# Forward pass of a small transformer with stick-breaking attention and experts

A Trainium2 kernel in raw Bass, and a series of changes to it. Each change is traced through the code, then its result is given.

The kernel streams most weights as `UNIT`-wide blocks into a ring of `RAW` slots; the Activation engine makes `w_hi`, the Vector engine makes the remainder `w_lo`, and the Tensor engine multiplies with three matmuls per product in `mm3`. Activations are turned through PSUM and split in the same way into `act_hi` and `act_lo`. One large SBUF tensor, `arena`, is cut into regions by column constants, and each stage (stick-breaking attention, pooling, feed-forward, two further attentions, expert lookup with top-k) lays its own buffers over it. Each engine runs its own program, and only explicit semaphores order them, with `Tally` keeping the value that most waits need, also inside runtime loops. In `stick_breaking` the head pairs rotate through the eight PSUM banks, two banks a pair, while Activation, Vector and GpSimd pass `ln`, `soft`, `stay` and `logw` along.

## The inputs

The reference program's inputs, by name, type and shape:

~~~text
x: float32 [1, 256, 1024]
p: float32 [2, 1, 256, 256]
norm_ffn1: float32 [2, 1024]
w_ffn1_gu: float32 [2, 1024, 5632]
w_ffn1_down: float32 [2, 2816, 1024]
norm_mix: float32 [2, 1024]
w_qkv: float32 [1, 1024, 3072]
q_norm: float32 [1, 64]
k_norm: float32 [1, 64]
w_o: float32 [1, 1024, 1024]
w_pool_in: float32 [1, 1024, 1024]
w_pool_grp: float32 [1, 4, 256, 256]
pool_scale: float32 [1, 1024]
norm_ffn2: float32 [2, 1024]
w_ffn2_gu: float32 [2, 1024, 5632]
w_ffn2_down: float32 [2, 2816, 1024]
norm_ple: float32 [2, 1024]
w_ple_gate: float32 [2, 1024, 1024]
w_ple_proj: float32 [2, 256, 1024]
mla_w_in_2: float32 [1, 1024, 704]
mla_q_norm_2: float32 [1, 384]
mla_kv_norm_2: float32 [1, 256]
mla_w_uq_2: float32 [1, 384, 8, 192]
mla_w_ukv_2: float32 [1, 256, 8, 256]
mla_w_o_2: float32 [1, 1024, 1024]
dsa_w_in_2: float32 [1, 1024, 3656]
dsa_w_o_2: float32 [1, 1024, 1024]
peer_w_q_2: float32 [2, 1024, 2048]
peer_sub_keys_2: float32 [2, 2, 8, 128, 128]
peer_w_down_2: float32 [2, 16384, 1024]
peer_w_up_2: float32 [2, 16384, 1024]
ln_gain_2: float32 [2, 2, 1024]
ln_bias_2: float32 [2, 2, 1024]
~~~

## The kernel

This version passes the check below. Parts that the changes do not touch are left out, as marked.

~~~python
import numpy as np
from contextlib import ExitStack, contextmanager
import concourse.bass as bass
from concourse import mybir
F32 = mybir.dt.float32
F32R = mybir.dt.float32r
U32 = mybir.dt.uint32
ALU = mybir.AluOpType
ACT = mybir.ActivationFunctionType
AX_X = mybir.AxisListType.X
P = 128
D = 1024
T = 256
TB = T // P
KD = D // P
DEPTH = 2
D_FF = 2816
FC = D_FF // P
HEADS, HD = 16, 64
WINDOWS = (2, 4, 8, 16)
EPS, LN_EPS = 1e-6, 1e-5
ALPHA = (2 * DEPTH) ** 0.25
Q_RANK, KV_RANK, ROPE = 384, 256, 64
H2 = 8
IDX = 64
TOPK = min(256, T // 4)
NK = 128
K16 = 16
UNIT = 1024
RAW, SPLIT = 6, 4
PAIR = 384
NEG = -1e30
TAKEN = -3e38
TURN = 12
RING = 6
HOT = 4
IDENT, IOTA, HALF, ONE, QG, KG, G_MLA = 0, 128, 256, 257, 258, 259, 260
G_NORM = 265
G_LN = G_NORM + 8 * KD
N_CONST = G_LN + 2 * DEPTH * 2 * KD
ARENA = NK * T
A_Q, A_K, A_V, A_QT, A_KT = 0, 2048, 4096, 6144, 8192
A_STAY, A_LOGW = 10240, 16384
A_TMP, A_SOFT, A_LN = 22528, 24064, 25600
A_STICKC = 27136
A_FFN = 24576
A_XN, A_SQ = 28672, 30720
A_POOLC, A_SCALE = 10240, 12288
M_C, M_QR, M_ROT, M_QRT, M_KRD, M_KRT, M_RA, M_RB, M_SM, M_PT, M_ROPE = (
    0, 2048, 3072, 10240, 11264, 11520, 12288, 13312, 16384, 19456, 27136)
S_I, S_IROT, S_IT, S_KID, S_KIT, S_RA, S_RB, S_SM, S_PT, S_QROT, S_KROT, S_IDX, S_ROPE, S_RELU, S_W, S_SEL = (
    12288, 13568, 10240, 11264, 11520, 14592, 16640, 18688, 21760, 24832, 18688, 26880, 27648, 30720,
    31488, 32256)
E_Q, E_SK, E_S = 0, 4096, 28672
X_P0, X_P1, X_CA, X_CB, X_I1, X_I2, X_G, X_EQ = 0, 256, 512, 768, 1024, 1280, 1536, 1792
STICK_COLS, ROPE_COLS = PAIR + 2 * P, 768
def unit_plan():
    ffn = 3 * FC
    plan = []
    for i in range(DEPTH):
        plan += [("ffn", ffn)]
        plan += [("qkv", 3 * KD), ("wo", KD)] if i == 0 else [("pool", KD), ("grp", 2)]
        plan += [("ffn", ffn), ("gate", KD), ("ple", 3)]
    plan += [("mla_in", KD), ("mla_qr", 2), ("mla_qn", 3), ("mla_kn", 2), ("mla_v", 2), ("mla_o", KD)]
    plan += [("peer_q", 16), ("down", NK), ("up", NK)]
    plan += [("dsa_in", 4 * KD), ("dsa_o", KD)]
    plan += [("peer_q", 16), ("down", NK), ("up", NK)]
    return plan
PAIRS_A_TURN = 2
TOPK_TURNS = TB * H2 // PAIRS_A_TURN
POOL_HOT, ACT_HOT = 2, 2
TOPK_STEPS = 17
KEPT_MLA = 3 + 1 + DEPTH + 1
N_UNITS = sum(n for _, n in unit_plan()) + SPLIT
N_UNITS += N_UNITS % RAW
class Tally:
    def __init__(self, eng, start=()):
        self.eng, self.at, self.step, self.i = eng, dict(start), {}, None
    def value(self, sem):
        v = self.at.get(sem.name, 0)
        return v if self.i is None else v + self.step.get(sem.name, 0) * self.i
    def after(self, sem, n=1):
        self.at[sem.name] = self.at.get(sem.name, 0) + n
        return self.value(sem)
    skip = after
    @contextmanager
    def loop(self, turns, steps):
        base = dict(self.at)
        self.step = {s.name: n for s, n in steps}
        with self.eng.Fori(0, turns) as i:
            self.i = i
            yield i
        for name in set(self.at) | set(self.step):
            grew = self.at.get(name, 0) - base.get(name, 0)
            assert grew == self.step.get(name, 0), (name, grew, self.step.get(name, 0))
            self.at[name] = base.get(name, 0) + grew * turns
        self.i, self.step = None, {}
def program(nc, stream, x_in_dram, consts, stickc, poolc, scalec, ropec, lnc, subkeys, out):
    with ExitStack() as ctx:
# ... lines 100 to 102 left out
        arena = ctx.enter_context(nc.sbuf_tensor("arena", [P, ARENA], F32))
        first_hot = ctx.enter_context(nc.sbuf_tensor("first_hot", [P, HOT, 4, NK], F32))
        second_hot = ctx.enter_context(nc.sbuf_tensor("second_hot", [P, HOT, 4, NK], F32))
        raw = ctx.enter_context(nc.sbuf_tensor("raw", [P, RAW, UNIT], F32))
        def in_place(name, shape, offset):
            return nc.alloc_sbuf_tensor_at(name, shape, F32R, offset=offset)
# ... lines 109 to 113 left out
        def sb(name, shape, dt=F32):
            return ctx.enter_context(nc.sbuf_tensor(name, shape, dt))
        def sem(name):
            return ctx.enter_context(nc.semaphore(name))
# ... lines 118 to 127 left out
        ps = ctx.enter_context(nc.psum_tensor("ps", [P, 8, 512], F32))
# ... lines 129 to 191 left out
        def area(at, n):
            return arena[:, at:at + n]
        def tok(at, n):
            return area(at, TB * n).rearrange("p (b n) -> p b n", b=TB)
        def blk(at, n, w=T):
            return area(at, n * w).rearrange("p (k t) -> p k t", k=n)
        def acc(s, n=D):
            return ps[:, 4 * s:4 * s + 4, :].rearrange("p (b h) c -> p b (h c)", b=TB)[:, :, 0:n]
# ... lines 200 to 208 left out
        N_PAIRS = HEADS // 2
# ... lines 210 to 212 left out
        def _(sp):
# ... lines 214 to 216 left out
            with sp.Fori(1, N_UNITS // RAW) as i:
                for s in range(RAW):
                    sp.wait_ge(unit_used, i * RAW + (s - RAW + 1))
                    sp.dma_start(raw[:, s, :], stream[i * RAW + s]).then_inc(landed[s], 16)
            sp.wait_ge(x_ready, TB * (4 * DEPTH + 2 * DEPTH))
            sp.dma_start(out.rearrange("(b p) d -> p b d", b=TB), x[:, :, :]).then_inc(out_done, 16)
            sp.wait_ge(out_done, 16)
        @block.gpsimd
        def _(pool):
            t = Tally(pool)
            pool.dma_start(cst[:, :], consts).then_inc(consts_in, 16)
            pool.wait_ge(consts_in, 16)
            def power(src, dst, n):
                pool.wait_ge(var_ready, t.after(var_ready))
                pool.tensor_tensor(small[:, dst:dst + n], small[:, src:src + n],
                                   cst[:, HALF:HALF + 1].broadcast_to([P, n]), ALU.pow).then_inc(rstd_ready, 1)
            def norm():
                for b in range(TB):
                    power(b, 16 + b, 1)
            def x_changed():
                pool.wait_ge(x_ready, t.after(x_ready, TB))
            def stick_breaking():
                m = area(A_STICKC, PAIR).unsqueeze(1).broadcast_to([P, 2, PAIR])
                soft = blk(A_SOFT, 4, PAIR)
                for p in range(N_PAIRS):
                    pool.wait_ge(soft_done, t.after(soft_done))
                    pool.tensor_tensor(stay[:, 2 * p:2 * p + 2, :], soft[:, 2 * (p % 2):2 * (p % 2) + 2, :], m,
                                       ALU.mult).then_inc(stay_ready, 1)
                for p in range(N_PAIRS):
                    pool.wait_ge(w_exp, t.after(w_exp))
                    w = logw[:, 2 * p:2 * p + 2, :]
                    pool.tensor_tensor(w, w, m, ALU.mult).then_inc(w_ready, 1)
            for i in range(DEPTH):
                norm()
                x_changed()
                if i == 0:
                    pool.dma_start(area(A_STICKC, STICK_COLS), stickc).then_inc(stick_in, 16)
                else:
                    pool.dma_start(area(A_POOLC, 2048), poolc).then_inc(pool_in, 16)
                    pool.dma_start(area(A_SCALE, D), scalec).then_inc(pool_in, 16)
                norm()
                if i == 0:
                    power(32, 64, 32)
                    power(32, 64, 32)
                    pool.wait_ge(stick_in, t.after(stick_in, 16))
                    stick_breaking()
                x_changed()
                norm()
                x_changed()
                norm()
                x_changed()
            for i in range(DEPTH):
                at = M_ROPE if i == 0 else S_ROPE
                pool.dma_start(area(at, ROPE_COLS), ropec).then_inc(rope_in, 16)
                pool.dma_start(pad[:, :], lnc[2 * i]).then_inc(ln_in, 16)
                if i == 0:
                    power(0, 16, 4)
                norm()
                x_changed()
                pool.dma_start(area(E_SK, 2048), subkeys[i]).then_inc(subkeys_in, 16)
                pool.wait_ge(hot_ready, t.after(hot_ready, 3))
                def one_hots(q, s):
                    first = small[:, 80 + 4 * s:80 + 4 * s + POOL_HOT]
                    pool.tensor_copy(first, hot[:, 0, bass.ds(q * 4, POOL_HOT)]).then_inc(pool_step, 1)
                    pool.wait_ge(pool_step, t.after(pool_step))
                    pool.sem_inc(pool_past, 1)
                    for j in range(POOL_HOT):
                        ins = pool.tensor_scalar(first_hot[:, s, j, :], iota, first[:, j:j + 1], None, ALU.is_equal)
                    ins.then_inc(hot1_done, 1)
                for s in range(HOT):
                    one_hots(s, s)
                with t.loop(T // (4 * HOT) - 1, [(gates_done, HOT), (pool_step, HOT)]) as n:
                    for s in range(HOT):
                        pool.wait_ge(gates_done, t.after(gates_done))
                        one_hots(n * HOT + (HOT + s), s)
                t.skip(gates_done, HOT)
                pool.wait_ge(gates_used, t.after(gates_used, T // 4))
                pool.dma_start(pad[:, :], lnc[2 * i + 1]).then_inc(ln_in, 16)
                norm()
                x_changed()
        @block.scalar
        def _(act):
            t = Tally(act, {unit_used.name: -SPLIT})
            units = [0]
            def step(ins):
                ins.then_inc(act_step, 1)
                act.wait_ge(act_step, t.after(act_step))
            def split(n=1):
                for _ in range(n):
                    u = units[0]
                    units[0] += 1
                    act.wait_ge(landed[u % RAW], t.after(landed[u % RAW], 16))
                    free = t.after(unit_used)
                    if u >= SPLIT:
                        act.wait_ge(unit_used, free)
                    act.activation(w_hi[:, u % SPLIT, :], raw[:, u % RAW, :], ACT.Copy).then_inc(hi_done, 1)
            def unit_steps(n):
                return [(landed[s], 16 * n // RAW) for s in range(RAW)] + [(unit_used, n)]
            def looped_split(turns, n):
                with t.loop(turns, unit_steps(n)):
                    split(n)
            def squares(pending=0, first=False):
                for b in range(TB):
                    if first:
                        act.wait_ge(x_in, 16)
                    else:
                        act.wait_ge(x_ready, t.after(x_ready))
                    act.activation(sq[:, b, :], x[:, b, :], ACT.Square,
                                   accum_out=small[:, 8 + b:9 + b]).then_inc(stat_ready, 1)
                    if b < pending:
                        split()
            def turned_high(gain=None, banks=4):
                for b in range(banks):
                    act.wait_ge(turned, t.after(turned))
# ... lines 331 to 336 left out
                    ins.then_inc(turned_hi, 1)
            def turned_ln(n):
                for b in range(4):
                    act.wait_ge(turned, t.after(turned))
                    for k in (2 * b, 2 * b + 1):
                        g = G_LN + 2 * KD * n + k
                        ins = act.activation(xT[:, k, :], ps[:, 4 + b, (k % 2) * T:(k % 2) * T + T], ACT.Identity,
                                             scale=cst[:, g:g + 1], bias=cst[:, g + KD:g + KD + 1])
                    step(ins)
                    act.activation(act_hi[:, 2 * b:2 * b + 2, :], xT[:, 2 * b:2 * b + 2, :],
                                   ACT.Copy).then_inc(turned_hi, 1)
            def keep_turned(dst, banks, gain=1.0):
                for n, b in enumerate(banks):
                    act.wait_ge(turned, t.after(turned))
                    act.activation(dst[:, 512 * n:512 * n + 512], ps[:, b, :], ACT.Copy,
                                   scale=gain).then_inc(turned_kept, 1)
            def product_done():
                act.wait_ge(unit_used, t.value(unit_used))
            def keep_acc(dst, s, n=D, func=ACT.Copy):
# ... lines 356 to 358 left out
                ins.then_inc(acc_kept, 1)
            def norm(g, pending=0, first=False):
                squares(pending, first)
                turned_high(G_NORM + KD * g)
            def ffn():
                def chunk(s, units_after=1):
                    act.wait_ge(unit_used, t.value(unit_used) + units_after)
                    act.activation(silu[:, s, :], ps[:, 4 + s, 0:T], ACT.Silu).then_inc(silu_done, 1)
                    split()
                    act.wait_ge(h_ready, t.after(h_ready))
                    act.activation(h_hi[:, s, :], prod[:, s, :], ACT.Copy).then_inc(h_hi_ready, 1)
                    split(2)
                chunk(0, 2)
                with t.loop(5, [(h_ready, 4)] + unit_steps(12)):
                    for j in range(4):
                        chunk((j + 1) % 2)
                chunk(1)
            def stick_breaking():
                tmp, ln = blk(A_TMP, 4, PAIR), blk(A_LN, 4, PAIR)
                for p in range(N_PAIRS):
                    act.wait_ge(z_done, t.after(z_done))
                    z = ps[:, 2 * (p % 4):2 * (p % 4) + 2, 0:PAIR]
                    m = tmp[:, 2 * (p % 2):2 * (p % 2) + 2, :]
                    step(act.activation(m, z, ACT.Abs))
                    step(act.activation(m, m, ACT.Exp, scale=-1.0))
                    if p >= 2:
                        act.wait_ge(z_used, t.after(z_used))
                    act.activation(ln[:, 2 * (p % 2):2 * (p % 2) + 2, :], m, ACT.Ln,
                                   bias=cst[:, ONE:ONE + 1]).then_inc(ln_done, 1)
                t.skip(z_used, 2)
                for p in range(N_PAIRS + 1):
                    if p < N_PAIRS:
                        act.wait_ge(c_used, t.after(c_used))
                        w = logw[:, 2 * p:2 * p + 2, :]
                        act.activation(w, w, ACT.Exp).then_inc(w_exp, 1)
                    if p >= 1:
                        heads_high(p - 1, 4 + (p - 1) % 4)
            def heads_high(k, bank):
                act.wait_ge(o_done, t.after(o_done))
                act.activation(act_hi[:, k, :], ps[:, bank, 0:T], ACT.Copy).then_inc(o_hi, 1)
            def attention(sm_at, pt_at):
                sm, pT = blk(sm_at, H2, PAIR), blk(pt_at, H2, PAIR)
                for n in range(H2 + 2):
                    if n < H2:
                        act.wait_ge(max_ready, t.after(max_ready))
                        for b, (lo, hi) in enumerate(((0, P), (P, PAIR))):
                            ins = act.activation(sm[:, n, lo:hi], sm[:, n, lo:hi], ACT.Exp,
                                                 bias=stats[:, 2 * n + b:2 * n + b + 1],
                                                 accum_out=stats[:, 16 + 2 * n + b:17 + 2 * n + b])
                        ins.then_inc(e_done, 1)
                    if 1 <= n <= H2:
                        act.wait_ge(p_turned, t.after(p_turned))
                        act.activation(pT[:, n - 1, :], ps[:, 4 + (n - 1) % 2, 0:PAIR], ACT.Copy).then_inc(p_kept, 1)
                    if n >= 2:
                        heads_high(n - 2, 6 + n % 2)
            def layer_norm():
                for b in range(TB):
                    act.wait_ge(mean_ready, t.after(mean_ready))
                    act.activation(sq[:, b, :], x[:, b, :], ACT.Square,
                                   bias=small[:, 12 + b:13 + b],
                                   accum_out=small[:, 10 + b:11 + b]).then_inc(stat_ready, 1)
            for i in range(DEPTH):
                if i == 0:
# ... lines 422 to 550 left out
                def one_hots(q, s):
                    for j in range(ACT_HOT):
                        d = near[:, ACT_HOT * s + j, :]
                        ins = act.activation(d, iota, ACT.Abs, bias=hot[:, 1, bass.ds(q * 4 + (4 - ACT_HOT + j), 1)],
                                             scale=-1.0)
                    step(ins)
                    for j in range(ACT_HOT):
                        at = q * 4 + (4 - ACT_HOT + j)
                        ins = act.activation(second_hot[:, s, 4 - ACT_HOT + j, :], near[:, ACT_HOT * s + j, :], ACT.Relu,
                                             bias=hot[:, 2, bass.ds(at, 1)], scale=hot[:, 3, bass.ds(at, 1)])
                    ins.then_inc(hot3_done, 1)
# ... lines 562 to 584 left out
        def _(dve):
            t = Tally(dve)
            units = [0]
            def step(ins):
                ins.then_inc(dve_step, 1)
                dve.wait_ge(dve_step, t.after(dve_step))
            def split(n=1):
                for _ in range(n):
                    u = units[0]
                    units[0] += 1
                    dve.wait_ge(hi_done, t.after(hi_done))
                    dve.tensor_tensor(w_lo[:, u % RAW, :], raw[:, u % RAW, :],
                                      w_hi[:, u % SPLIT, :].bitcast(F32), ALU.subtract).then_inc(lo_done, 1)
# ... lines 598 to 603 left out
            def turned_low(gain=None):
                for b in range(4):
                    dve.wait_ge(turned_hi, t.after(turned_hi))
                    if gain is None:
                        ins = dve.tensor_tensor(act_lo[:, 2 * b:2 * b + 2, :].rearrange("p k t -> p (k t)"),
                                                ps[:, 4 + b, :],
                                                act_hi[:, 2 * b:2 * b + 2, :].rearrange("p k t -> p (k t)").bitcast(F32),
                                                ALU.subtract)
                    else:
                        for k in (2 * b, 2 * b + 1):
                            ins = low_with_gain(k, ps[:, 4 + b, (k % 2) * T:(k % 2) * T + T], gain)
                    ins.then_inc(act_ready, 1)
# ... lines 616 to 618 left out
            def turned_ln():
                for b in range(4):
                    dve.wait_ge(turned_hi, t.after(turned_hi))
                    dve.tensor_tensor(act_lo[:, 2 * b:2 * b + 2, :], xT[:, 2 * b:2 * b + 2, :],
                                      act_hi[:, 2 * b:2 * b + 2, :].bitcast(F32), ALU.subtract).then_inc(act_ready, 1)
            def norm(g, pending=0):
                for b in range(TB):
                    variance(b, 8, EPS)
                    if b < pending:
                        split()
                    dve.wait_ge(rstd_ready, t.after(rstd_ready))
                    dve.tensor_scalar(diag[:, b, :], ident, small[:, 16 + b:17 + b], None,
                                      ALU.mult).then_inc(rows_ready, 1)
                split(max(0, pending - TB))
                turned_low(G_NORM + KD * g)
            def ffn():
                def chunk(s, units_after=2):
                    dve.wait_ge(silu_done, t.after(silu_done))
                    dve.tensor_tensor(prod[:, s, :], silu[:, s, :], ps[:, 4 + s, T:2 * T],
                                      ALU.mult).then_inc(h_ready, 1)
                    split()
                    dve.wait_ge(h_hi_ready, t.after(h_hi_ready))
                    dve.tensor_tensor(h_lo[:, s, :], prod[:, s, :], h_hi[:, s, :].bitcast(F32),
                                      ALU.subtract).then_inc(h_lo_ready, 1)
                    split(units_after)
# ... lines 644 to 649 left out
                for b in range(TB):
                    dve.scalar_tensor_tensor(x[:, b, :], acc(0)[:, b, :], 0.5, x[:, b, :], ALU.mult,
                                             ALU.add).then_inc(x_ready, 1)
            def head_norm(rows, scale, eps):
                dve.wait_ge(acc_kept, t.after(acc_kept))
                flat = rows.rearrange("p b n -> p (b n)")
# ... lines 656 to 658 left out
                dve.tensor_scalar(small[:, 32:64], small[:, 32:64], scale, eps, ALU.mult,
                                  ALU.add).then_inc(var_ready, 1)
                dve.wait_ge(rstd_ready, t.after(rstd_ready))
                heads = flat.rearrange("p (h d) -> p h d", d=HD)
                dve.tensor_tensor(heads, heads, small[:, 64:96].unsqueeze(2).broadcast_to([P, 32, HD]),
                                  ALU.mult).then_inc(rows_ready, 1)
            def heads_low(k, bank):
                dve.wait_ge(o_hi, t.after(o_hi))
                dve.tensor_tensor(act_lo[:, k, :], ps[:, bank, 0:T], act_hi[:, k, :].bitcast(F32),
                                  ALU.subtract).then_inc(act_ready, 1)
            def stick_breaking():
                ln, soft = blk(A_LN, 4, PAIR), blk(A_SOFT, 4, PAIR)
                for p in range(N_PAIRS):
                    s = slice(2 * (p % 2), 2 * (p % 2) + 2)
                    z = ps[:, 2 * (p % 4):2 * (p % 4) + 2, 0:PAIR]
                    dve.wait_ge(ln_done, t.after(ln_done))
                    if p >= 2:
                        dve.wait_ge(stay_ready, t.after(stay_ready))
                    dve.scalar_tensor_tensor(soft[:, s, :], z, 0.0, ln[:, s, :], ALU.max,
                                             ALU.add).then_inc(soft_done, 1)
                    dve.scalar_tensor_tensor(logw[:, 2 * p:2 * p + 2, :], z, 0.0, ln[:, s, :], ALU.min,
                                             ALU.subtract).then_inc(z_used, 1)
                t.skip(stay_ready, 2)
                dve.wait_ge(z_used, N_PAIRS)
                for p in range(N_PAIRS + 2):
                    if p < N_PAIRS:
                        dve.wait_ge(c_done, t.after(c_done))
                        w = logw[:, 2 * p:2 * p + 2, :]
                        dve.tensor_tensor(w, w, ps[:, 2 * (p % 2):2 * (p % 2) + 2, 0:PAIR],
                                          ALU.subtract).then_inc(c_used, 1)
                    if p >= 2:
                        heads_low(p - 2, 4 + (p - 2) % 4)
            def rope(dst, src, ra, rb, at, half):
                n, h = src.shape[1], src.shape[2]
                cos, sin = (area(a, TB * half).rearrange("p (b d) -> p b d", b=TB).unsqueeze(2)
# ... lines 694 to 702 left out
                return dve.tensor_tensor(dst[:, :, :, half:2 * half], a2, b2, ALU.add)
            def heads_of(at, h, d, row=None, off=0):
                row = row or h * d
                return tok(at, row)[:, :, off:off + h * d].rearrange("p b (h d) -> p b h d", h=h)
            def attention(sm_at, mask, scale):
                sm = blk(sm_at, H2, PAIR)
                parts = ((0, P), (P, PAIR))
# ... lines 710 to 730 left out
            def layer_norm():
                product_done(1)
                for b in range(TB):
                    step(dve.scalar_tensor_tensor(x[:, b, :], x[:, b, :], ALPHA, acc(0)[:, b, :], ALU.mult,
                                                  ALU.add, accum_out=small[:, 8 + b:9 + b]))
                    dve.tensor_scalar(small[:, 12 + b:13 + b], small[:, 8 + b:9 + b], -1.0 / D, None,
                                      ALU.mult).then_inc(mean_ready, 1)
                dve.wait_ge(mean_ready, t.after(mean_ready, TB))
                for b in range(TB):
                    variance(b, 10, LN_EPS)
                    if b == 0:
                        split()
                    dve.wait_ge(rstd_ready, t.after(rstd_ready))
                    dve.tensor_scalar(x[:, b, :], x[:, b, :], small[:, 12 + b:13 + b], small[:, 16 + b:17 + b],
                                      ALU.add, ALU.mult).then_inc(rows_ready, 1)
            def finish_x():
                dve.wait_ge(ln_in, t.after(ln_in, 16))
                for b in range(TB):
                    xb = x[:, b, :]
                    step(dve.tensor_tensor(xb, xb, ln_g, ALU.mult))
                    dve.tensor_tensor(xb, xb, ln_b, ALU.add).then_inc(x_ready, 1)
            step(dve.memset(zero[:, :].bitcast(F32), 0.0))
            split(SPLIT)
            dve.wait_ge(x_in, 16)
            dve.wait_ge(consts_in, 16)
            for i in range(DEPTH):
# ... lines 757 to 759 left out
                if i == 0:
# ... lines 761 to 769 left out
                    for b in range(TB):
                        dve.tensor_tensor(x[:, b, :], acc(0)[:, b, :], x[:, b, :], ALU.add).then_inc(x_ready, 1)
                else:
                    split(KD)
# ... lines 774 to 777 left out
                    for b in range(TB):
                        step(dve.tensor_tensor(sq[:, b, :], acc(0)[:, b, :], area(A_SCALE, D), ALU.mult))
                        dve.tensor_tensor(x[:, b, :], sq[:, b, :], x[:, b, :], ALU.add).then_inc(x_ready, 1)
                norm(4 * i + 2, i + 1)
                ffn()
                norm(4 * i + 3, 1)
                split(KD)
                dve.wait_ge(acc_kept, t.after(acc_kept))
                product_done(3)
                for b in range(TB):
                    step(dve.tensor_tensor(sq[:, b, :], acc(1)[:, b, :], sigma[:, b, :], ALU.mult))
                    dve.tensor_tensor(x[:, b, :], sq[:, b, :], x[:, b, :], ALU.add).then_inc(x_ready, 1)
            split(3)
            for i in range(DEPTH):
                if i == 0:
                    turned_low()
                else:
                    turned_ln()
                    finish_x()
                if i == 0:
                    c_tok = tok(M_C, 704)
                    split(KD)
                    dve.wait_ge(acc_kept, t.after(acc_kept))
                    dve.wait_ge(rope_in, t.after(rope_in, 16))
                    tables = (M_ROPE, M_ROPE + 64)
                    krd = tok(M_KRD, P)
                    kr4 = lambda off: krd[:, :, off:off + ROPE].unsqueeze(2)
                    step(rope(kr4(0), heads_of(M_C, 1, ROPE, 704, 640), heads_of(M_RA, 1, ROPE),
# ... lines 806 to 809 left out
                    dve.tensor_scalar(small[:, 2:4], small[:, 10:12], 1.0 / KV_RANK, EPS, ALU.mult,
                                      ALU.add).then_inc(var_ready, 1)
                    dve.wait_ge(rstd_ready, t.after(rstd_ready))
                    for c, (lo, hi) in enumerate(((0, Q_RANK), (Q_RANK, Q_RANK + KV_RANK))):
                        for b in range(TB):
                            ins = dve.tensor_scalar(c_tok[:, b, lo:hi], c_tok[:, b, lo:hi],
                                                    small[:, 16 + 2 * c + b:17 + 2 * c + b], None, ALU.mult)
                    ins.then_inc(rows_ready, 1)
                    for b in range(3):
                        dve.wait_ge(turned_hi, t.after(turned_hi))
# ... lines 820 to 824 left out
                    rope(heads_of(M_ROT, H2, ROPE), heads_of(M_QR, H2, ROPE), heads_of(M_RA, H2, ROPE),
                         heads_of(M_RB, H2, ROPE), tables, 32).then_inc(rows_ready, 1)
                    split(3)
                    split(2)
# ... lines 829 to 831 left out
                else:
# ... lines 833 to 843 left out
                    dve.tensor_scalar(i_tok[:, :, 576:584], i_tok[:, :, 576:584], (H2 * IDX) ** -0.5, None, ALU.mult)
                    dve.tensor_copy(kid[:, :, IDX:P], kid[:, :, 0:IDX]).then_inc(rows_ready, 1)
                    split(KD)
                    dve.wait_ge(acc_kept, t.after(acc_kept))
                    rope(heads_of(S_QROT, H2, P), heads_of(A_Q, H2, P), heads_of(S_RA, H2, P),
                         heads_of(S_RB, H2, P), wide, 64).then_inc(rows_ready, 1)
                    split(KD)
                    dve.wait_ge(acc_kept, t.after(acc_kept))
                    rope(heads_of(S_KROT, H2, P), heads_of(A_K, H2, P), heads_of(S_RA, H2, P),
                         heads_of(S_RB, H2, P), wide, 64).then_inc(rows_ready, 1)
                    split(KD)
                    t.skip(acc_kept)
# ... lines 856 to 868 left out
                    work, sel = area(S_W, PAIR), area(S_SEL, PAIR)
                    step(dve.tensor_tensor(work, score, area(S_ROPE + 128, PAIR), ALU.add))
                    for _ in range(TOPK // 8):
                        dve.max(rank[:, 0:8], work[:, 0:P])
                        step(dve.max(rank[:, 8:16], work[:, P:PAIR]))
                        dve.match_replace(work[:, 0:P], rank[:, 0:8], work[:, 0:P], TAKEN)
                        step(dve.match_replace(work[:, P:PAIR], rank[:, 8:16], work[:, P:PAIR], TAKEN))
                    step(dve.tensor_scalar(sel, work, TAKEN / 2, NEG, ALU.is_gt, ALU.mult))
                    attention(S_SM, sel, P ** -0.5)
                split(KD - 1)
                layer_norm()
                turned_ln()
                finish_x()
                split(2 * H2)
                p0, p1 = pad[:, X_P0:X_P0 + T], pad[:, X_P1:X_P1 + T]
                ca, cb = pad[:, X_CA:X_CA + T], pad[:, X_CB:X_CB + T]
                eq = pad[:, X_EQ:X_EQ + T].rearrange("p (k a) -> p k a", k=K16)
                val, best, idx_f, ab_f = rank[:, 0:32], rank[:, 32:48], rank[:, 48:80], rank[:, 80:112]
                idx_u, pos, ab_u = rank_u[:, 0:32], rank_u[:, 32:48], rank_u[:, 48:80]
                grid = lambda a: a.rearrange("p (a b) -> p a b", a=K16)
                row16 = lambda a: a.unsqueeze(1).broadcast_to([P, K16, K16])
                col16 = lambda a: a.unsqueeze(2).broadcast_to([P, K16, K16])
                i16 = cst[:, IOTA:IOTA + K16]
                def take(n):
                    dve.tensor_copy(p0, arena[:, bass.ds(n * T + E_S, T)]).then_inc(scores_taken, 1)
                    dve.wait_ge(scores_taken, t.after(scores_taken))
                def first8(n):
# ... lines 896 to 914 left out
                def best8(n):
                    step(dve.max(best[:, 0:8], ca))
                    dve.tensor_copy(idx_f, idx_u)
                    dve.max_index(pos[:, 0:8], best[:, 0:8], ca)
                    step(dve.match_replace(cb, best[:, 0:8], ca, TAKEN))
                def best16(n):
                    step(dve.max(best[:, 8:16], cb))
                    dve.tensor_copy(pad[:, bass.ds(n * K16 + X_G, K16)], best)
                    step(dve.max_index(pos[:, 8:16], best[:, 8:16], cb))
                    dve.tensor_scalar(ab_u[:, 0:16], pos, 4, None, ALU.logical_shift_right)
                    step(dve.tensor_scalar(ab_u[:, 16:32], pos, 15, None, ALU.bitwise_and))
                    step(dve.tensor_copy(ab_f, ab_u))
                def decode(f, at):
                    def piece(n):
                        step(dve.tensor_tensor(eq, row16(i16), col16(ab_f[:, 16 * f:16 * f + 16]), ALU.is_equal))
                        step(dve.tensor_tensor(eq, eq, row16(idx_f[:, 16 * f:16 * f + 16]), ALU.mult))
                        step(dve.tensor_reduce(pad[:, bass.ds(n * K16 + at, K16)], eq, AX_X, ALU.add))
                    return piece
                dve.wait_ge(work_kept, t.after(work_kept, 2 * H2 + 8))
                t.skip(work_kept, NK)
                pieces = [(first8,), (first8_at,), (second8,), (second8_at,), (best8,),
                          (best16, decode(0, X_I1), decode(1, X_I2))]
                with t.loop(TOPK_TURNS, [(hi_done, TURN), (scores_taken, PAIRS_A_TURN),
                                         (dve_step, PAIRS_A_TURN * TOPK_STEPS)]) as n:
                    for j in range(TURN):
                        pair = n * PAIRS_A_TURN + j // len(pieces)
                        if j % len(pieces) == 0:
                            take(pair)
                        split()
                        for piece in pieces[j % len(pieces)]:
                            piece(pair)
# ... lines 946 to 957 left out
                dve.wait_ge(hot_ready, t.after(hot_ready, 3))
                def one_hots(q, s):
                    for j in range(POOL_HOT, 4):
                        dve.tensor_scalar(first_hot[:, s, j, :], iota, hot[:, 0, bass.ds(q * 4 + j, 1)], None,
                                          ALU.is_equal)
                    for j in range(4 - ACT_HOT):
                        ins = dve.tensor_scalar(second_hot[:, s, j, :], iota,
                                                hot[:, 1, bass.ds(q * 4 + j, 1)], hot[:, 2, bass.ds(q * 4 + j, 1)],
                                                ALU.is_equal, ALU.mult)
                    ins.then_inc(hot2_done, 1)
                def use_gates(q, s):
                    dve.wait_ge(gates_done, t.after(gates_done))
                    cols = keep[:, :, bass.ds(q * 4, 4)].rearrange("p c t -> p t c")
                    dve.tensor_tensor(cols, ps[:, 4 + s, :].rearrange("p (t c) -> p t c", t=4), cols,
# ... lines 972 to 981 left out
                def chunk_low(c, j):
                    dve.wait_ge(eh_hi, t.after(eh_hi))
                    dve.tensor_tensor(act_lo[:, j, :], keep[:, bass.ds(c, 1), :].rearrange("p a t -> p (a t)"),
                                      act_hi[:, j, :].bitcast(F32), ALU.subtract).then_inc(eh_ready, 1)
                for j in range(RING):
                    chunk_low(j, j)
                with t.loop(NK // TURN, [(hi_done, TURN), (eh_hi, TURN)]) as n:
                    for j in range(TURN):
                        split()
                        chunk_low(n * TURN + (RING + j), j % RING)
                for j in range(NK % TURN - RING):
                    split()
                    chunk_low(NK - NK % TURN + RING + j, j % RING)
                split(RING - 1)
                layer_norm()
            finish_x()
        @block.tensor
        def _(pe):
            t = Tally(pe)
            units = [0]
            def unit():
                pe.wait_ge(lo_done, t.after(lo_done))
                units[0] += 1
                return units[0] - 1
            def mm3(dst, lhs, rhs, first, last, **kw):
                pe.matmul(dst, lhs[0], rhs[0], start=first, stop=False, **kw)
                pe.matmul(dst, lhs[0], rhs[1], start=False, stop=False, **kw)
                return pe.matmul(dst, lhs[1], rhs[0], start=False, stop=last, **kw)
            def w(s, lo, n):
                return w_hi[:, s % SPLIT, lo:lo + n], w_lo[:, s % RAW, lo:lo + n]
# ... lines 1012 to 1030 left out
            def turn_rows(src, banks):
                for n, bank in enumerate(banks):
                    turn([src[:, :, P * k:P * k + P] for k in (2 * n, 2 * n + 1)], bank)
            def turn_x(product=False):
                for b in range(TB):
                    pe.wait_ge(rows_ready, t.after(rows_ready))
                    for k in range(KD):
                        dst = ps[:, 4 + k // 2, T * (k % 2) + P * b:T * (k % 2) + P * b + P]
                        src = x[:, b, P * k:P * k + P]
                        if product:
                            ins = pe.matmul(dst, src, diag[:, b, :], start=True, stop=True)
                        else:
                            ins = pe.transpose(dst, src, ident)
                        if b == TB - 1 and k % 2:
                            ins.then_inc(turned, 1)
            def norm():
                turn_x(True)
# ... lines 1048 to 1206 left out
            for i in range(DEPTH):
# ... lines 1208 to 1212 left out
                if i == 0:
# ... lines 1214 to 1244 left out
                    pe.wait_ge(acc_kept, t.after(acc_kept))
                    pe.wait_ge(rows_ready, t.after(rows_ready))
                    turn_rows(tok(M_ROT, 512), range(2))
                    pe.wait_ge(turned_kept, t.after(turned_kept, 2))
# ... lines 1249 to 1254 left out
                else:
# ... lines 1256 to 1261 left out
                    pe.wait_ge(acc_kept, t.after(acc_kept))
                    pe.wait_ge(rows_ready, t.after(rows_ready))
                    turn_rows(tok(S_IROT, 512), range(2))
                    turn([tok(S_KID, P)], 2)
                    pe.wait_ge(acc_kept, t.after(acc_kept))
                    pe.wait_ge(rows_ready, t.after(rows_ready))
                    turn_rows(tok(S_QROT, D), range(4, 8))
                    pe.wait_ge(turned_kept, t.after(turned_kept, 3))
                    pe.wait_ge(rows_ready, t.after(rows_ready))
                    turn_rows(tok(S_KROT, D), range(4))
                    pe.wait_ge(turned_kept, t.after(turned_kept, 8))
# ... lines 1273 to 1275 left out
                            pe.wait_ge(relu_done, t.after(relu_done))
                        r = slice(64 * (h % 2), 64 * (h % 2) + 64)
                        for lo, q0, keys in ((0, 0, P), (P, P, T)):
                            ins = pe.matmul(ps[:, 4 + h % 4, lo:lo + keys], qiT[r, h // 2, q0:q0 + P], kiT[r, 0:keys],
                                            start=True, stop=True)
                        ins.then_inc(i_done, 1)
                    t.skip(relu_done, 4)
                    attention(S_SM, S_PT, lambda h: ((kT[:, h, :], qT[:, h, :]),))
                rows(0, KD, fresh=False)
                turn_x()
                def expert_features(bank, fresh=False):
                    s = unit()
                    for k in range(KD):
                        if fresh and k % 2 == 0:
                            pe.wait_ge(act_ready, t.after(act_ready))
                        ins = mm3(ps[:, 4 + bank, 0:T], w(s, P * k, P), a(k), k == 0, k == KD - 1)
                    ins.then_inc(unit_used, 1)
                for n in range(2 * H2):
                    if n >= 4:
# ... lines 1295 to 1319 left out
                def gate_matrices(s):
                    pe.wait_ge(hot1_done, t.after(hot1_done))
                    pe.wait_ge(hot2_done, t.after(hot2_done))
                    pe.wait_ge(hot3_done, t.after(hot3_done))
                    for j in range(4):
                        ins = pe.matmul(ps[:, 4 + s, NK * j:NK * j + NK], first_hot[:, s, j, :],
                                        second_hot[:, s, j, :], start=True, stop=True)
                    ins.then_inc(gates_done, 1)
                for s in range(HOT):
                    gate_matrices(s)
# ... lines 1330 to 1352 left out
def _blocks(w):
    return w.reshape(-1, P, w.shape[1])
# ... lines 1355 to 1409 left out
def _consts(v):
# ... lines 1411 to 1415 left out
    c[:, QG] = np.tile(v["q_norm"][0], 2)
    c[:, KG] = np.tile(v["k_norm"][0], 2)
# ... lines 1418 to 1455 left out
def kernel(**inputs):
# ... lines 1457 to 1474 left out
    args = [nc.dram_tensor(f"in_{name}", a.shape, mybir.dt.from_np(a.dtype), kind="ExternalInput").ap()
            for name, a in arrays.items()]
    out = nc.dram_tensor("out", (T, D), F32, kind="ExternalOutput").ap()
# ... lines 1478 to 1481 left out
~~~

## The check

Each version is built for the chip and then run in the instruction-level simulator with its race detector on. The run must end, and the outputs must be finite and agree with the reference within bounds. A version can fail by a data race (a PSUM bank conflict among them), a semaphore race, a deadlock, NaN or inf, wrong values, a read of memory that it has not written, or a refusal by the build. The simulator fills memory that was never written with NaN and refuses most reads of bytes that still belong to an earlier tile.

## Change 1, to the kernel above

~~~diff
--- before.py
+++ after.py
@@ -41,7 +41,7 @@
 ARENA = NK * T
 A_Q, A_K, A_V, A_QT, A_KT = 0, 2048, 4096, 6144, 8192
 A_STAY, A_LOGW = 10240, 16384
-A_TMP, A_SOFT, A_LN = 22528, 24064, 25600
+A_LN, A_SOFT = 22528, 25600
 A_STICKC = 27136
 A_FFN = 24576
 A_XN, A_SQ = 28672, 30720
@@ -69,7 +69,7 @@
 PAIRS_A_TURN = 2
 TOPK_TURNS = TB * H2 // PAIRS_A_TURN
 POOL_HOT, ACT_HOT = 2, 2
-TOPK_STEPS = 17
+TOPK_STEPS = 14
 KEPT_MLA = 3 + 1 + DEPTH + 1
 N_UNITS = sum(n for _, n in unit_plan()) + SPLIT
 N_UNITS += N_UNITS % RAW
@@ -374,18 +374,17 @@
                         chunk((j + 1) % 2)
                 chunk(1)
             def stick_breaking():
-                tmp, ln = blk(A_TMP, 4, PAIR), blk(A_LN, 4, PAIR)
-                for p in range(N_PAIRS):
-                    act.wait_ge(z_done, t.after(z_done))
-                    z = ps[:, 2 * (p % 4):2 * (p % 4) + 2, 0:PAIR]
-                    m = tmp[:, 2 * (p % 2):2 * (p % 2) + 2, :]
-                    step(act.activation(m, z, ACT.Abs))
-                    step(act.activation(m, m, ACT.Exp, scale=-1.0))
-                    if p >= 2:
-                        act.wait_ge(z_used, t.after(z_used))
-                    act.activation(ln[:, 2 * (p % 2):2 * (p % 2) + 2, :], m, ACT.Ln,
-                                   bias=cst[:, ONE:ONE + 1]).then_inc(ln_done, 1)
-                t.skip(z_used, 2)
+                ln = blk(A_LN, 8, PAIR)
+                for g in range(0, N_PAIRS, 4):
+                    for p in range(g, g + 4):
+                        act.wait_ge(z_done, t.after(z_done))
+                        m = ln[:, 2 * (p % 4):2 * (p % 4) + 2, :]
+                        step(act.activation(m, ps[:, 2 * (p % 4):2 * (p % 4) + 2, 0:PAIR], ACT.Abs))
+                        ins = act.activation(m, m, ACT.Exp, scale=-1.0)
+                    step(ins)
+                    for p in range(g, g + 4):
+                        m = ln[:, 2 * (p % 4):2 * (p % 4) + 2, :]
+                        act.activation(m, m, ACT.Ln, bias=cst[:, ONE:ONE + 1]).then_inc(ln_done, 1)
                 for p in range(N_PAIRS + 1):
                     if p < N_PAIRS:
                         act.wait_ge(c_used, t.after(c_used))
@@ -667,16 +666,16 @@
                 dve.tensor_tensor(act_lo[:, k, :], ps[:, bank, 0:T], act_hi[:, k, :].bitcast(F32),
                                   ALU.subtract).then_inc(act_ready, 1)
             def stick_breaking():
-                ln, soft = blk(A_LN, 4, PAIR), blk(A_SOFT, 4, PAIR)
+                ln, soft = blk(A_LN, 8, PAIR), blk(A_SOFT, 4, PAIR)
                 for p in range(N_PAIRS):
-                    s = slice(2 * (p % 2), 2 * (p % 2) + 2)
+                    s, r = slice(2 * (p % 2), 2 * (p % 2) + 2), slice(2 * (p % 4), 2 * (p % 4) + 2)
                     z = ps[:, 2 * (p % 4):2 * (p % 4) + 2, 0:PAIR]
                     dve.wait_ge(ln_done, t.after(ln_done))
                     if p >= 2:
                         dve.wait_ge(stay_ready, t.after(stay_ready))
-                    dve.scalar_tensor_tensor(soft[:, s, :], z, 0.0, ln[:, s, :], ALU.max,
+                    dve.scalar_tensor_tensor(soft[:, s, :], z, 0.0, ln[:, r, :], ALU.max,
                                              ALU.add).then_inc(soft_done, 1)
-                    dve.scalar_tensor_tensor(logw[:, 2 * p:2 * p + 2, :], z, 0.0, ln[:, s, :], ALU.min,
+                    dve.scalar_tensor_tensor(logw[:, 2 * p:2 * p + 2, :], z, 0.0, ln[:, r, :], ALU.min,
                                              ALU.subtract).then_inc(z_used, 1)
                 t.skip(stay_ready, 2)
                 dve.wait_ge(z_used, N_PAIRS)
@@ -882,7 +881,7 @@
                 split(2 * H2)
                 p0, p1 = pad[:, X_P0:X_P0 + T], pad[:, X_P1:X_P1 + T]
                 ca, cb = pad[:, X_CA:X_CA + T], pad[:, X_CB:X_CB + T]
-                eq = pad[:, X_EQ:X_EQ + T].rearrange("p (k a) -> p k a", k=K16)
+                eq = pad[:, X_P0:X_P0 + 2 * T].rearrange("p (k a) -> p k a", a=K16)
                 val, best, idx_f, ab_f = rank[:, 0:32], rank[:, 32:48], rank[:, 48:80], rank[:, 80:112]
                 idx_u, pos, ab_u = rank_u[:, 0:32], rank_u[:, 32:48], rank_u[:, 48:80]
                 grid = lambda a: a.rearrange("p (a b) -> p a b", a=K16)
@@ -924,16 +923,20 @@
                     dve.tensor_scalar(ab_u[:, 0:16], pos, 4, None, ALU.logical_shift_right)
                     step(dve.tensor_scalar(ab_u[:, 16:32], pos, 15, None, ALU.bitwise_and))
                     step(dve.tensor_copy(ab_f, ab_u))
-                def decode(f, at):
-                    def piece(n):
-                        step(dve.tensor_tensor(eq, row16(i16), col16(ab_f[:, 16 * f:16 * f + 16]), ALU.is_equal))
-                        step(dve.tensor_tensor(eq, eq, row16(idx_f[:, 16 * f:16 * f + 16]), ALU.mult))
-                        step(dve.tensor_reduce(pad[:, bass.ds(n * K16 + at, K16)], eq, AX_X, ALU.add))
-                    return piece
+                def decode(n):
+                    step(dve.tensor_tensor(eq, i16.unsqueeze(1).broadcast_to([P, 2 * K16, K16]),
+                                           ab_f.unsqueeze(2).broadcast_to([P, 2 * K16, K16]), ALU.is_equal))
+                    for f in range(2):
+                        half = eq[:, K16 * f:K16 * f + K16, :]
+                        ins = dve.tensor_tensor(half, half, row16(idx_f[:, K16 * f:K16 * f + K16]), ALU.mult)
+                    step(ins)
+                    step(dve.tensor_reduce(pad[:, X_I1:X_I1 + 2 * T].rearrange("p (f t) -> p f t", f=2)
+                                           [:, :, bass.ds(n * K16, K16)],
+                                           eq.rearrange("p (f k) a -> p f k a", f=2), AX_X, ALU.add))
                 dve.wait_ge(work_kept, t.after(work_kept, 2 * H2 + 8))
                 t.skip(work_kept, NK)
                 pieces = [(first8,), (first8_at,), (second8,), (second8_at,), (best8,),
-                          (best16, decode(0, X_I1), decode(1, X_I2))]
+                          (best16, decode)]
                 with t.loop(TOPK_TURNS, [(hi_done, TURN), (scores_taken, PAIRS_A_TURN),
                                          (dve_step, PAIRS_A_TURN * TOPK_STEPS)]) as n:
                     for j in range(TURN):
~~~

The change computes Abs, Exp and Ln in place in eight `ln` blocks, in groups of four pairs, and decodes both index halves together in an `eq` laid over `X_P0` and `X_P1`. Two things are to be checked: whether `z_done` orders each `ln` overwrite after the Vector engine's reads four pairs earlier, and whether `p0` and `p1` are dead whenever `decode` writes `eq`.

`ln = blk(A_LN, 8, PAIR)` covers columns 22528 to 25600, two blocks for each of four pairs; `soft` ends at 27136, where `A_STICKC` begins. Pair p's blocks are overwritten by the Abs of pair p + 4, behind `act.wait_ge(z_done, t.after(z_done))`. That pair's scores land in banks `2 * (p % 4)`, which the Vector engine reads for pair p. The Tensor engine's lines are untouched, and the kernel above, with the same banks and the same reads of `z`, passed with the race detector on, so the refill is ordered after those reads. Each Vector instruction reading `z` also reads `ln`, and the second raises `z_used`; the fifth `z_done` therefore follows pair 0's reads of both. Four pairs fill eight banks once, so a group never blocks itself.

`decode` is a pair's last piece, after `best16`, and `eq` covers `pad` columns 0 to 512. `take` then refills all 256 columns of `p0`. At pair 0 of the passing kernel above `p1` still held `lnc` data, so the pieces before `decode`, which are unchanged, must write it before reading it. Three steps replace six, and 17 - 3 = 14 is `TOPK_STEPS`.

Verdict: it passes the check.

Result: the version passed the check.

## Change 2, on top of change 1

~~~diff
--- before.py
+++ after.py
@@ -41,7 +41,7 @@
 ARENA = NK * T
 A_Q, A_K, A_V, A_QT, A_KT = 0, 2048, 4096, 6144, 8192
 A_STAY, A_LOGW = 10240, 16384
-A_LN, A_SOFT = 22528, 25600
+A_TMP, A_SOFT, A_LN = 22528, 24064, 25600
 A_STICKC = 27136
 A_FFN = 24576
 A_XN, A_SQ = 28672, 30720
@@ -52,7 +52,7 @@
     12288, 13568, 10240, 11264, 11520, 14592, 16640, 18688, 21760, 24832, 18688, 26880, 27648, 30720,
     31488, 32256)
 E_Q, E_SK, E_S = 0, 4096, 28672
-X_P0, X_P1, X_CA, X_CB, X_I1, X_I2, X_G, X_EQ = 0, 256, 512, 768, 1024, 1280, 1536, 1792
+X_P0, X_P1, X_CA, X_CB, X_I1, X_I2, X_G = 0, 256, 512, 768, 1024, 1280, 1536
 STICK_COLS, ROPE_COLS = PAIR + 2 * P, 768
 def unit_plan():
     ffn = 3 * FC
~~~

The change restores the earlier constants `A_TMP`, `A_SOFT` and `A_LN`, and drops the constant `X_EQ` with its value. Two things are to be checked: whether the eight `PAIR`-wide blocks of `ln` starting at `A_LN` stay clear of every live arena region, including `A_STICKC`, and whether no remaining line reads the name `X_EQ`.

`A_LN` is 25600 here, while `ln = blk(A_LN, 8, PAIR)` still takes 8 × 384 = 3072 columns and ends at 28672. GpSimd's table begins at `A_STICKC`, 27136, and has `STICK_COLS` = 640 columns. Pair p's blocks begin at 25600 + 768 * (p % 4), so pair 2 owns 27136 to 27904, which covers the whole table.

GpSimd's mask `m` is the first 384 of those columns. Its multiply for pair 0 waits for `soft_done` at 1; the Vector engine raised that after `ln_done` at 1, which the Activation engine's Ln of pair 0 raised. The Ln instructions of pairs 1 and 2 come later, and the one for pair 2 writes column 27136 onward. The chain ends at pair 0's Ln, so this write and GpSimd's read of `m` are unordered: a race on `arena`. The lost mask is a second fault, visible only in the final comparison.

At the second place, seven names take seven values, and `eq` is built from `X_P0`.

Verdict: it fails with a data race.

Result: the version failed with a data race.

~~~text
RaceCondition: Single-core race (core 0)
READ(arena) without proper synchronization with prior op WRITE(arena) which is Activation instruction #183, but this READ is only synchronized with Activation instructions through #181.
Prior Instruction I-732 : ACT Activation out=[dt.float32@arena_set+27136:[[32768, 128], [1, 768]]] in=[dt.float32@arena_set+27136:[[32768, 128], [1, 768]], dt.float32@cst_set+257:[[393, 128], [1, 1]], 1, 0] func=ActivationFunctionType.Ln  update:S[ln_done]++1
Current Instruction I-152 :  PL TensorTensor wait:S[soft_done]>=1 out=[dt.float32@arena_set+10240:[[32768, 128], [1, 768]]] in=[dt.float32@arena_set+24064:[[32768, 128], [1, 768]], dt.float32@arena_set+27136:[[32768, 128], [0, 2], [1, 384]]] op=AluOpType.mult  update:S[stay_ready]++1
~~~

## Change 3, on top of change 1

This one passes the check and is taken as given; later changes start from it.

~~~diff
--- before.py
+++ after.py
@@ -52,7 +52,7 @@
     12288, 13568, 10240, 11264, 11520, 14592, 16640, 18688, 21760, 24832, 18688, 26880, 27648, 30720,
     31488, 32256)
 E_Q, E_SK, E_S = 0, 4096, 28672
-X_P0, X_P1, X_CA, X_CB, X_I1, X_I2, X_G, X_EQ = 0, 256, 512, 768, 1024, 1280, 1536, 1792
+X_P0, X_P1, X_CA, X_CB, X_I1, X_I2, X_G = 0, 256, 512, 768, 1024, 1280, 1536
 STICK_COLS, ROPE_COLS = PAIR + 2 * P, 768
 def unit_plan():
     ffn = 3 * FC
~~~

## Change 4, on top of change 3

~~~diff
--- before.py
+++ after.py
@@ -673,9 +673,9 @@
                     dve.wait_ge(ln_done, t.after(ln_done))
                     if p >= 2:
                         dve.wait_ge(stay_ready, t.after(stay_ready))
-                    dve.scalar_tensor_tensor(soft[:, s, :], z, 0.0, ln[:, r, :], ALU.max,
+                    dve.scalar_tensor_tensor(soft[:, s, :], z, 0.0, ln[:, s, :], ALU.max,
                                              ALU.add).then_inc(soft_done, 1)
-                    dve.scalar_tensor_tensor(logw[:, 2 * p:2 * p + 2, :], z, 0.0, ln[:, r, :], ALU.min,
+                    dve.scalar_tensor_tensor(logw[:, 2 * p:2 * p + 2, :], z, 0.0, ln[:, s, :], ALU.min,
                                              ALU.subtract).then_inc(z_used, 1)
                 t.skip(stay_ready, 2)
                 dve.wait_ge(z_used, N_PAIRS)
~~~

The change makes both Vector engine instructions in the first loop of `stick_breaking` index `ln` with the two-pair slice `s` instead of the four-pair slice `r`. Two things are to be checked: whether the `ln` blocks read for pair `p` are those that the Activation engine wrote for pair `p`, and whether `ln_done` and `z_done` keep those blocks from being rewritten during the reads.

The Activation engine writes pair p's logarithm to the two blocks from `2 * (p % 4)`: pair 0 into blocks 0 and 1, pair 2 into 4 and 5, pair 4 into 0 and 1 again. The Vector engine now reads from `2 * (p % 2)`. For pair 2 that is blocks 0 and 1, which hold pair 0's values or whatever pair 4 has put over them, so pairs 2, 3, 6 and 7 use the wrong blocks.

Pair 4's Abs overwrites blocks 0 and 1, from column 22528, once `z_done` reaches 5. Its scores go to banks 0 and 1, whose last Vector reads were pair 0's; pair 2 reads `z` from banks 4 and 5, so the reuse of banks 0 and 1 gives no reason to wait for pair 2. `ln_done` runs from Activation to Vector and holds back no Activation write. Pair 2 moreover starts only after `stay_ready` is 1. Its second instruction, which fills `logw[:, 2 * p:2 * p + 2, :]`, can thus read `ln` while pair 4's Abs writes there: a race on `arena`. The wrong pairs would show only in the output comparison, after this.

Verdict: it fails with a data race.

Result: the version failed with a data race.

~~~text
RaceCondition: Single-core race (core 0)
WRITE(arena) without proper synchronization with prior op READ(arena) which is DVE instruction #179, but this WRITE is only synchronized with DVE instructions through #175.
Prior Instruction I-4086 : DVE TensorScalarPtr out=[dt.float32@arena_set+17920:[[32768, 128], [1, 768]]] in=[dt.float32@ps_set+2048:[[4096, 128], [512, 2], [1, 384]], 0, dt.float32@arena_set+22528:[[32768, 128], [1, 768]]] op0=AluOpType.min reverse0=False op1=AluOpType.subtract reverse1=False apply_transpose=False is_tensor_scalar_addr=False is_scalar_tensor_tensor=True is_tensor_tensor_scan=False negate_second_output=False  update:S[z_used]++1
[cut]
~~~
